# A change to a kernel

A Trainium2 kernel in raw Bass. Each change is traced through the code before it is run; then its result is given, and at the end why.

## The inputs

From the reference program:

~~~python
D_MODEL = 1024
BATCH = 1
SEQ = 512
DEPTH = 2
GRID_W = 64
D_MIX = D_MODEL
ATTN_WIDTH = D_MIX // 2
SSD_WIDTH = D_MIX - ATTN_WIDTH
HEAD_DIM = 64
N_Q_HEADS = ATTN_WIDTH // HEAD_DIM
N_KV_HEADS = 2
KV_WIDTH = N_KV_HEADS * HEAD_DIM
Q_BLOCK = 128
ROPE_THETA = 10000.0
ROPE_AXIS_DIM = HEAD_DIM // 2
SSD_HEAD_DIM = 64
SSD_HEADS = SSD_WIDTH // SSD_HEAD_DIM
SSD_GROUPS = 2
D_STATE = 128
D_CONV = 5
CONV_PAD = D_CONV // 2
CHUNK = 128
CONV_CH = SSD_WIDTH + 2 * SSD_GROUPS * D_STATE
DT_MIN = 0.001
DT_MAX = 0.1
D_IN_PROJ = ATTN_WIDTH + 2 * KV_WIDTH + SSD_WIDTH + CONV_CH + 2 * SSD_HEADS
D_FF = -(-8 * D_MODEL // (3 * 256)) * 256
EPS = 1e-6
DEPTH_2 = 1
HG_HEADS = 8
HG_HEAD_DIM = 128
HG_WIDTH = HG_HEADS * HG_HEAD_DIM
HG_CHUNK = 64
LRU_WIDTH = D_MODEL
LRU_HEADS = 8
LRU_HEAD_DIM = LRU_WIDTH // LRU_HEADS
LRU_CONV = 4
LRU_C = 8.0
CONV_WIDTH = D_MODEL
CONV_KERNEL = 31
N_BRANCH = 3
D_FF_2 = 2816
_first_inputs = second_inputs
_narrow_inputs = second_inputs
def setup_inputs(seed=0):
    out = dict(first_inputs(seed))
    for name, value in second_inputs(seed + 1).items():
        if name != "x":
            out[name + "_2"] = value
    return out
def setup_inputs(seed=0):
    import zlib
    import numpy as np
    out = dict(_drawn_inputs(seed))
    spreads = {}
    factors = {'q_norm_w': 8.0,
     'k_norm_w': 8.0,
     'cv_dw_b_2': 3.15,
     'cv_ln_g_2': 5.155,
     'cv_ln_b_2': 5.108}
    for name, (base, spread) in spreads.items():
        noise = np.random.default_rng([zlib.crc32(name.encode()), seed]).standard_normal(out[name].shape)
        drawn = base * np.exp(spread * noise) if base else spread * noise
        out[name] = __import__('jax').numpy.asarray(drawn.astype(out[name].dtype))
    for name, factor in factors.items():
        out[name] = (out[name] * factor).astype(out[name].dtype)
    return out
~~~

## The kernel

This version passes the check below. Parts that the changes do not touch are left out, as marked.

~~~python
import numpy as np
import concourse.bass as bass
from concourse import mybir
F32 = mybir.dt.float32
F32R = mybir.dt.float32r
U8 = mybir.dt.uint8
ALU = mybir.AluOpType
ACT = mybir.ActivationFunctionType
AX = mybir.AxisListType.X
P = 128
T = 512
D = 1024
DT = 8
FT = 22
NH = 8
CH = 4
RAW = 4
SPL = 4
LOOK = 3
SLOT = 1024
PARTS = (range(0, 11), range(11, 22))
PART = 11
DOWN = (((0, 6), (6, 5)), ((11, 6), (17, 5)))
SEVEN = range(4, FT, 2)
PRODUCTS = ((0, 0, True), (1, 0, True), (2, 0, True), (0, 1, False), (0, 0, False), (1, 0, False), (2, 0, False))
HALVES = (slice(0, T // 2), slice(T // 2, T))
LEVELS = (1, 2, 4, 8, 16, 32, 64)
LAST = len(LEVELS) + 2
TAPS = 31
MIX_PART = {"hf": 1024, "hq": 0, "hg": 3072, "ca": 6144, "cb": 7168}
MIX_ORDER = [(what, j + i) for j in range(0, 6, 2) for group in (("hf",), ("hq",), ("hg",), ("ca", "cb")) for i in range(2) for what in group]
MIX_ORDER += [(what, j) for group in (("hf", "hq", "hg"), ("ca", "cb")) for j in (6, 7) for what in group]
IN_ORDER = (4, 0, 10, 11, 12, 13, 14, 15, 1, 2, 3, 16, 17)
TOKEN_COLUMNS = np.concatenate([np.arange(768, 1280), np.arange(640, 768), np.arange(2304, 2320)])
WIDE = 400
RESCALED = ({(5, 3): 0, (6, 0): 2, (7, 1): 4, (7, 3): 6}, {(3, 2): 0, (5, 1): 2, (6, 0): 4, (7, 3): 6})
SPLIT_SUMS = (5, 7)
TINY = 2.0 ** -63
NORM_FFN = (1, 3, 5, 7)
ADD_FFN = (1, 3, 4, 6)
ADD_SCALE = (1.0, 1.0, 1.0, 1.0, 0.5, 1.0, 0.5)
AFTER_FFN = {2: 0, 5: 1, 6: 2, 8: 3}
AFTER_NORM = {1: 2, 3: 5, 5: 6, 7: 8}
TOKEN_NORM = (0, 2, 6)
GROUP = {
    **dict.fromkeys(["xT", "bT", "zT", "pT"], "turn"),
    **dict.fromkeys(["add", "hadd", "padd"], "add"),
    **dict.fromkeys(["uhi", "snap"], "uhi"),
    **dict.fromkeys(["gs", "dd", "ww", "cc"], "gs"),
    **dict.fromkeys(["scale", "ss", "sd", "tsum"], "scale"),
    **dict.fromkeys(["xscale", "hscale"], "xscale"),
    **dict.fromkeys(["sum", "hsum", "rmm", "romm", "cmm", "mean"], "ones"),
    **dict.fromkeys(["acc", "slo"], "acc"),
    **dict.fromkeys(["shi", "sq", "hsq", "rsq", "rosq", "csq", "sv"], "square"),
    **dict.fromkeys(["root", "hroot", "rroot", "roroot", "croot"], "rooted"),
    **dict.fromkeys(["hlo", "flo", "ylo", "yls", "sslo", "tlo"], "xlow"),
    **dict.fromkeys(["hhi", "fhi", "yhi", "yhs", "sshi", "thi"], "xhigh"),
}
def plan():
    s = []
    def fm(name, i, c0, rows=((0, DT),)):
        for r0, nr in rows:
            s.append((name, i, r0, nr, c0, P))
    def tm(name, i, c0):
        for r0 in range(0, DT, 2):
            s.append((name, i, r0, 2, c0, 512))
# ... lines 67 to 79 left out
    def ffn(a, b):
        for part, down in zip(PARTS, DOWN):
            for j in part:
                fm(a, 0, j * P)
                fm(a, 0, 2816 + j * P)
            for j in range(DT):
                fm(b, 0, j * P, down)
# ... lines 87 to 99 left out
    def branch(x):
        for j in range(8):
            fm(m, 0, 8192 + x * D + j * P)
            fm("w_branch_2", x, j * P)
# ... lines 104 to 126 left out
SIGNALS = (
# ... lines 128 to 137 left out
TIMES = {
# ... lines 139 to 157 left out
    "yhs": (("act", 1.0438),), "mu": (("act", 2.44),), "csq": (("act", 0.124),), "croot": (("act", 1.7419),),
    "cvsilu": (("act", 0.71467),), "low": (("dve", 1.23),), "ulo": (("dve", 0.80699),), "scale": (("dve", 1.192),),
    "hlo": (("dve", 0.39186),), "acc": (("dve", 0.38239),), "gs": (("dve", 1.005),), "mul": (("dve", 0.64242),),
    "flo": (("dve", 0.21674),), "add": (("dve", 2.5532),), "xscale": (("dve", 0.48202),), "conv": (("dve", 3.2),),
# ... lines 162 to 165 left out
    "gyb": (("dve", 2.0358),), "zout": (("dve", 0.35826),), "yz": (("act", 0.58785), ("dve", 0.93762),),
    "max": (("dve", 0.7),), "nrm": (("dve", 0.2),), "prs": (("act", 0.86353),), "yv": (("act", 0.37204), ("dve", 0.46663),),
    "hv": (("dve", 0.39296),), "cu": (("dve", 0.71489),), "rf": (("dve", 0.72479),), "tots": (("dve", 1.8794),),
    "up": (("dve", 0.46316),), "pick": (("dve", 0.38827),), "spread": (("act", 0.61122),), "half": (("act", 1.2432),),
# ... lines 170 to 173 left out
    "cc": (("dve", 0.95),), "sv": (("act", 1.4),), "ss": (("dve", 1.8),), "sd": (("dve", 1.25), ("act", 1.4)), "sshi": (("act", 1.03),),
    "sslo": (("dve", 1.23),), "tsum": (("dve", 3.0),), "thi": (("act", 1.03),), "tlo": (("dve", 1.23),), "padd": (("dve", 2.5532),), "hadd": (("dve", 0.48237),), "hsq": (("act", 0.63007),), "hsum": (("pe", 0.51453),),
    "hroot": (("act", 1.5269),), "hscale": (("dve", 0.75962),), "yls": (("dve", 0.24215),), "cen": (("dve", 1.2194),),
    "cscale": (("dve", 0.59131),),
}
DELAY = {"v": 0.38043, "zsilu": 0.77358, "pace1": 0.37491, "pace2": 6.0781, "turned": 0.81963, "sums": 0.30369, "ss": 1.401,
         "hsum": 0.075925, "picked": 0.55886, "lru": 5.6906, "sq": 0.27228, "third": 0.17664, "merged": 0.20081, "until": 0.087442}
MAIN_BANKS = (4, 6, 7)
HANDOVER = 0.17528
LOG_EXP = "natural_log_exp_and_others"
FUNCTIONS = {
# ... lines 185 to 189 left out
AHEAD = 1.409
PR_OF = [i % 3 if i < 8 else (3, 4, 2, 0, 1)[(i - 8) % 5] for i in range(4 * NH)]
PR_BEFORE = {i: max(k for k in range(i) if PR_OF[k] == PR_OF[i]) for i in range(4 * NH) if PR_OF[i] in PR_OF[:i]}
TOKEN_BLOCKS = (((0, 0), (1, 0), (2, 0), (3, 0)), ((0, 1), (0, 2), (0, 3), (1, 1)),
                ((1, 2), (1, 3), (2, 1), (3, 1)), ((2, 2), (3, 2), (2, 3), (3, 3)))
class Order:
    def __init__(self):
# ... lines 197 to 201 left out
        self.bank, self.after = {}, {}
# ... lines 203 to 205 left out
        self.used = 0
        self.slot_of, self.final, self.low, self.rhs, self.token = {}, {}, {}, {}, {}
        self.first, self.pair_of, self.product_end, self.products = {}, {}, {}, 0
        self.tokens = 0
        self.x = {}
        self.x_now = [("xload", j) for j in range(DT)]
        self.chains, self.filler, self.pace = [], [], 0.1
    def add(self, *step):
        group = GROUP.get(step[0], step[0])
        self.count[group] = self.n[step] = self.count.get(group, 0) + 1
        self.steps.append(step)
        t = self.now
        if FUNCTIONS.get(step[0], self.functions) != self.functions:
            self.functions = FUNCTIONS[step[0]]
            self.engine_end["act"] += 1.28
        for engine, us in TIMES.get(step[0], ()):
            t = self.engine_end[engine] = max(t, self.engine_end[engine]) + us
            if engine == "pe":
                self.now = t
            t += HANDOVER
        self.end[step] = t
        return step
    def take(self, key, ring="main"):
        self.run(lambda: any(b not in self.held for b in self.ring[ring]))
        b = min((b for b in self.ring[ring] if b not in self.held), key=lambda b: self.bank_end[b])
        self.held.add(b)
        self.bank[key], self.after[key] = b, self.emptied[b]
    def free(self, key, *evictions):
        b = self.bank[key]
        self.held.discard(b)
        self.emptied[b] = list(evictions)
        self.bank_end[b] = max(self.end[step] for _, step in evictions)
    def load(self):
        if self.next_load < len(self.slots):
            self.add("load", self.next_load)
            self.next_load += 1
    def advance(self, look=LOOK):
        while self.next_split < min(self.next_slot + look, self.used + SPL, len(self.slots)):
            k = self.next_split
            self.next_split += 1
            self.spawn(self.split(k, self.add("high", k)))
    def split(self, k, high):
        yield from self.until(high)
        self.low[k] = self.add("low", k)
        self.load()
    def slot(self, name, i, r0, c0):
        k = self.next_slot
        self.next_slot += 1
        s = self.slots[k]
        assert s[:3] + (s[4],) == (name, i, r0, c0), (s, name, i, r0, c0)
        self.advance()
        self.run(lambda: k in self.low)
        return k
    def release(self):
        self.used += 1
        self.advance()
    def spawn(self, chain):
        self.chains.append([self.now, chain])
    def resume(self, chain):
        got = next(chain[1], "end")
        if got == "end":
            self.chains = [c for c in self.chains if c is not chain]
        else:
            chain[0] = self.end[got] if isinstance(got, tuple) else self.now + got
    def beat(self):
        while any(c[0] <= self.now for c in self.chains):
            self.resume(min(self.chains, key=lambda c: c[0]))
            self.fill(self.now)
        self.fill(self.now)
    def fill(self, time):
        while self.filler and self.engine_end["dve"] <= time + AHEAD:
            got = next(self.filler[0], "end")
            if got == "end":
                self.filler.pop(0)
            elif got == "later":
                return
    def drain(self):
        while self.filler:
            got = next(self.filler[0], "end")
            if got == "end":
                self.filler.pop(0)
            elif got == "later":
                self.now += 0.5
    def run(self, ready=None):
        while self.chains and not (ready and ready()):
            chain = min(self.chains, key=lambda c: c[0])
            if chain[0] > self.now:
                self.fill(chain[0])
                self.now = max(self.now, chain[0])
            self.resume(chain)
    def until(self, *steps):
        while any(self.end.get(s, self.now + 1) > self.now for s in steps):
            yield 0.1
    def added(self, *steps):
        while any(s not in self.n for s in steps):
            yield 0.1
    def room(self, count=1, ring="side"):
        while sum(b not in self.held and self.bank_end[b] <= self.now for b in self.ring[ring]) < count:
            yield 0.1
    def product(self, p, rhs, name, i, c0, rows=((0, DT),)):
# ... lines 306 to 331 left out
    def product_tokens(self, p, rhs, name, i, c0, rescaled=None):
# ... lines 333 to 335 left out
        for r0 in range(0, DT, 2):
            k = self.slot(name, i, r0, c0)
            self.slot_of[p, r0] = k
            for c in range(CH):
                self.add("trow", p, r0, c)
                self.chunk(p, c)
                self.beat()
                if rescaled and (r0 // 2, c) in rescaled:
                    self.rescale(rhs[1], p, rescaled[r0 // 2, c])
        self.final[p] = k
    def chunk(self, p, c):
        if c == CH - 1:
            self.release()
        else:
            self.tokens += 1
            self.token[p, c] = self.tokens
    def tokens_taken(self, l):
        z, dt = ("z", l), self.add("dt", l)
        yield DELAY["v"]
        v = self.add("v", l)
        for c in (2, 3, 0, 1):
            yield DELAY["zsilu"]
            self.free((*z, c), ("act_zsilu", self.add("zsilu", l, c)))
            if c % 2:
                self.free((*z, "rest", c // 2), ("act_zsilu", ("zsilu", l, c)), ("act_v", v), ("act_dt", dt))
    def product_wide(self, p, rhs, name, i, c0, rescaled):
# ... lines 362 to 366 left out
        for r in range(DT):
            k = self.slot(name, i, r, c0)
            self.slot_of[p, r] = k
            early = r == 0 and p[1] == 0
            for c in range(CH if early else 0):
                self.add("zhigh", p, r, c)
# ... lines 373 to 379 left out
    def rescale(self, m, p, r0):
        self.run(lambda: ("root", m) in self.n)
        for j in (r0, r0 + 1):
            self.x["scale", m, j] = self.x_now[j]
            self.add("scale", m, j)
        for j in (r0, r0 + 1):
            self.after["hhi", m, j] = (p, j if (p, j) in self.slot_of else r0)
            self.add("hhi", m, j)
        for j in (r0, r0 + 1):
            self.add("hlo", m, j)
    def new_x(self, m, j):
        x = self.x_now[j]
        if m != 8:
            self.x["uhi", m, j] = self.x["ulo", m, j] = x
            self.add("uhi", m, j)
        self.x["sq", m, j] = x
        self.add("sq", m, j)
        if m != 8:
            self.add("ulo", m, j)
        if j > 0 and (m, j) != (8, DT - 1):
            self.add("acc", m, j)
    def sum_ahead(self):
        yield ("acc", 8, DT - 2)
        yield from self.room(2)
        self.take(("sum", 8, 0), "side")
        self.take(("sum", 8, 1), "side")
        self.add("sumx", 8)
# ... lines 407 to 422 left out
    def spill(self, i):
        self.x["spill", i] = list(self.x_now)
        self.add("spill", i)
    def restore(self, i):
        for j in range(DT):
            self.x_now[j] = self.add("back", i, j)
    def add_to_x(self, a, m, j):
        self.x["add", a, j] = self.x_now[j]
        self.x_now[j] = self.add("add", a, j)
        self.free(("out", a, j), ("dve_add", self.x_now[j]))
        self.new_x(m, j)
        if m == 8 and j == DT - 2:
            self.spawn(self.sum_ahead())
    def ffn(self, f, gate, up, down, i, up0):
        m = NORM_FFN[f]
        for pair in SEVEN:
            at_ = self.slots.index((gate, i, 0, DT, pair * P, P))
            self.pair_of[at_] = self.pair_of[at_ + 1] = (f, pair)
        self.x["sv", f] = list(self.x_now)
        self.advance(SPL)
        self.spawn(self.mean_square(m))
        self.product_group(("U", m), [(("gate", f, 0), gate, i, 0), (("up", f, 0), up, i, up0)])
# ... lines 445 to 447 left out
        for part, rows in zip(PARTS, DOWN):
            for j in part:
                if j + 1 in SEVEN:
                    self.spawn(self.weight_sums(f, j + 1))
                if j in SEVEN:
                    self.seven(f, gate, up, i, up0, j)
                else:
                    self.eight(f, gate, up, i, up0, j)
                self.add("fhi", f, j)
                self.add("flo", f, j)
                if m == 5 and 5 <= j < 5 + DT // 2:
                    self.run(lambda: ("sd", f) in self.n)
                    for t in (2 * j - 10, 2 * j - 9):
# ... lines 461 to 464 left out
            for j in range(DT):
                if part is not PARTS[-1]:
                    self.product(("part", f, j), ("F", f), down, i, j * P, rows)
                    self.x["padd", f, j] = self.x_now[j]
# ... lines 469 to 475 left out
    def eight(self, f, gate, up, i, up0, j):
        m = NORM_FFN[f]
        if j > 0:
            self.product(("gate", f, j), ("U", m), gate, i, j * P)
        self.free(("gate", f, j), ("dve_gs", self.add("gs", f, j)))
        self.add("silu", f, j)
        if j > 0:
            self.product(("up", f, j), ("U", m), up, i, up0 + j * P)
        self.free(("up", f, j), ("dve_mul", self.add("mul", f, j)))
    def seven(self, f, gate, up, i, up0, j):
        keys = ("seven", f, j, 0), ("seven", f, j, 1), ("seven", f, j, 2)
        for key in keys:
            self.take(key)
        slots = self.slot(gate, i, 0, j * P), self.slot(up, i, 0, up0 + j * P)
        self.slot_of["seven", f, j] = slots
        self.run(lambda: ("tlo", f, j, 1) in self.n)
        for u in range(7):
            for r in range(4):
                self.add("srow", f, j, u, r)
                if r == 3:
                    if u in (4, 6):
                        self.release()
                    else:
                        self.products += 1
                        self.product_end[f, j, u] = self.products
                self.beat()
            if u == 0 or u == 2:
                self.add("snap", f, j, u // 2)
            elif u == 1:
                self.add("dd", f, j)
            elif u == 5:
                self.add("ww", f, j)
                self.free(keys[0], ("dve_gs", self.add("gs", f, j)))
                self.add("silu", f, j)
        self.free(keys[1], ("dve_gs", ("gs", f, j)))
        self.free(keys[2], ("dve_gs", self.add("cc", f, j)))
        self.add("mul", f, j)
    def combined(self, f):
        yield self.add("sv", f)
        for k in range(4):
            if k < 3:
                done = self.add("ss", f, k)
            else:
                done = self.add("sd", f)
            yield done
            yield self.add("sshi", f, k)
            self.add("sslo", f, k)
    def weight_sums(self, f, j):
        yield from self.added(("sslo", f, 3))
        yield self.add("tsum", f, j)
        for k in range(2):
            self.add("thi", f, j, k)
        for k in range(2):
            yield ("thi", f, j, k)
            self.add("tlo", f, j, k)
    def last_tile(self, f, down, i, j):
        p = ("out", ADD_FFN[f], j)
        self.rhs[p] = ("F", f)
        self.take((*p, 0))
        self.take((*p, 1))
        for r0, nr in DOWN[-1]:
            k = self.slot(down, i, r0, j * P)
            for r in range(nr):
                self.slot_of[p, r0 + r] = (k, r, nr)
                self.add("hrow", p, r0 + r, 0)
                self.beat()
        self.final[p] = k
        self.spawn(self.last_half(0))
        for r in PARTS[-1]:
            _, i, nr = self.slot_of[p, r]
            self.add("hrow", p, r, 1)
            if i == nr - 1:
                self.release()
            self.beat()
        self.spawn(self.last_half(1))
    def last_half(self, h):
        self.add("hadd", h)
        yield self.add("hsq", h)
        yield from self.added(("sumx", 8))
        if h == 0:
            yield 1.6
        yield self.add("hsum", h)
        self.add("hroot", h)
        for j in range(DT):
            self.add("hscale", h, j)
            if j % 2:
                self.add("hstore", h, j - 1)
    def rotated(self, l, t):
        self.spawn(self.turned(l, t))
        if t > 0:
# ... lines 566 to 581 left out
    def turned(self, l, t):
        if t > 1:
            yield from self.added(("rope", l, t - 2))
        yield self.add("swap", l, t)
        yield DELAY["turned"]
        if t > 0:
            yield from self.added(("rope", l, t - 1))
        self.add("rcs", l, t)
    def head_chunk(self, l, i):
        if i >= 3:
            yield from self.added(("max", l, i - 1))
        yield self.add("max", l, i)
        if i >= 1:
            yield from self.added(("exp", l, i - 1))
# ... lines 596 to 628 left out
    def attention(self, l):
        yield from self.until(("v", l))
        for u in range(NH // 2 * CH):
            yield from self.until(("kdup", l), ("qlo", l, 1 + u // 4))
            if u >= 1:
                yield from self.added(("qk", l, u - 1))
            if u >= 2:
                yield from self.until(("exp", l, 2 * u - 3))
            while self.tokens_wait:
                yield 0.1
            self.spawn(self.pair_chunk(l, u))
            yield self.pace
    def conv(self, l, j):
        if j > 0:
            yield from self.added(("conv0", l, j - 1))
        yield self.add("conv0", l, j)
        if j > 0:
            yield from self.added(("conv", l, j - 1))
        done = self.add("conv", l, j)
        self.free(("xbc", l, j), ("dve_conv", done))
        if j % 2:
            yield done
            self.add("xsilu", l, j - 1)
            self.add("xsilu", l, j)
    def to_tokens(self, l):
# ... lines 654 to 657 left out
        for i in range(2):
            self.take(("xT", l, i), "side")
            last = self.add("xT", l, i)
        yield last
        self.free(("xT", l, 0), ("dve_xtd", self.add("xtd", l, 0)))
        self.free(("xT", l, 1), ("act_xta", self.add("xta", l, 1)))
# ... lines 664 to 723 left out
    def ssd_scores(self, l):
        yield from self.until(("xsilu", l, 7))
        for c in range(CH):
            if c > 0:
                yield from self.added(("w", l, c - 1, 1, 1))
            yield from self.room()
            self.take(("sc", l, c), "side")
            yield self.add("sc", l, c)
            self.free(("sc", l, c), ("dve_mask", self.add("mask", l, c)))
    def ssd_rows(self, l):
        for c in range(CH):
# ... lines 735 to 740 left out
            xc = self.add("xc", l, c)
            offs = [d for d in range(2) if (d, c) not in ((0, 0), (1, 3))]
            yield from self.until(*(("stadd", l, c - 1 if d == 0 else 2 - c, d) for d in offs))
            yield from self.room(len(offs) + 1)
# ... lines 745 to 783 left out
    def block1(self, l):
        self.add("tables", l)
        self.spill(l)
        self.advance(SPL)
        if l == 1:
            self.add("w45")
# ... lines 790 to 795 left out
        def raw(t, c0):
            self.product(("raw", l, t), ("H", 2 * l), "w_in", l, c0)
            taken(t)
        def taken(t):
            if t == 6:
                self.run(lambda: ("qlo", l, 0) in self.n)
            self.free(("raw", l, t), ("act_raw", self.add("raw", l, t)))
        self.ring.update(main=MAIN_BANKS, side=tuple(b for b in range(8) if b not in MAIN_BANKS))
        for chain in (self.to_tokens, self.ssd_states, self.attention):
            self.spawn(chain(l))
# ... lines 806 to 817 left out
        for chain in (self.ssd_decay, self.ssd_scores, self.ssd_rows):
            self.spawn(chain(l))
        self.run(lambda: ("yv", l, NH // 2 * CH - 1) in self.n and ("yb", l, CH - 1) in self.n)
        self.advance(SPL)
        self.product_group(("mixed", l), [(("out", 2 * l, j), "w_out", l, j * P) for j in range(CH)],
                           {DT - 4 + i: ("yz", l, i) for i in range(4)})
# ... lines 824 to 830 left out
        self.ffn(l, "w_gate", "w_up", "w_down", l, 0)
    def recurrences(self, *pair):
        for i in pair:
            yield from self.until(("fk", i))
            yield self.add("rf", i)
            self.add("tots", i)
        yield from self.until(*(("qsilu", i) for i in pair))
        for k in range(len(LEVELS) + 1):
            if k > 0:
                for i in pair:
                    up = self.add("up", i, k)
                yield up
            yield from self.room(len(pair))
            for i in pair:
                self.take(("lp", i, k), "side")
            for i in pair:
                last = self.add("lp", i, k)
                self.spawn(self.picked(i, k))
            yield last
        for i in pair:
            self.spawn(self.crossed(i))
    def crossed(self, j):
# ... lines 853 to 903 left out
    def all_taps(self):
        for j in range(0, 8, 2):
            while any(self.end.get(("cu", i), self.now + 1) > self.now for i in (j, j + 1)):
                yield "later"
            self.add("cv0", j)
            cv0 = self.add("cv0", j + 1)
            while self.end[cv0] > self.now:
                yield "later"
            for s in range(1, TAPS):
# ... lines 913 to 918 left out
    def conv_gate(self, j):
        if j >= 2:
            yield from self.added(("cu", j - 2))
        cbsig = self.add("cbsig", j)
        self.free(("cb", j), ("act_cbsig", cbsig))
        yield cbsig
        self.add("cu", j)
    def lru_in(self, j):
        self.spawn(self.gate_weights(j))
        self.product(("lx", j), ("H", 6), "w_in_mix_2", 0, 4096 + j * P)
        if j >= 2:
            self.run(lambda: ("xbt", j - 2) in self.n)
        self.free(("lx", j), ("act_lx", self.add("lx", j)))
        self.spawn(self.lru(j))
        self.product(("lg", j), ("H", 6), "w_in_mix_2", 0, 5120 + j * P)
        self.spawn(self.lru_gate(j))
    def lru_gate(self, j):
        if j >= 2:
            yield from self.added(("yl", j - 2))
        yield 0.0
        self.free(("lg", j), ("act_gelu", self.add("gelu", j)))
    def gate_weights(self, j):
        yield from self.added(("up", 6, LAST) if j < 2 else ("gates", j - 2))
        self.add("gwload", j)
# ... lines 943 to 996 left out
    def squared(self, j):
        yield DELAY["sq"] * j
        if j >= 1:
            yield from self.added(("cen", j - 1))
        if j >= 3:
            yield from self.added(("cacc", j - 2))
        yield self.add("cen", j)
        yield self.add("csq", j)
        if j > 0:
            if j > 1:
                yield from self.added(("cacc", j - 1))
            self.add("cacc", j)
    def third(self, j):
        yield DELAY["third"] * j
        yield self.add("cscale", j)
        if j > 0:
            yield from self.added(("cvsilu", j - 1))
        yield self.add("cvsilu", j)
        yield from self.added(("merge", 1, 7))
        if j > 0:
            yield from self.added(("yls", 2, j - 1))
        yield self.add("yhs", 2, j)
        self.add("yls", 2, j)
    def branch(self, x, j):
        self.product(("bg", x, j), ("H", 6), "w_in_mix_2", 0, 8192 + x * D + j * P)
        self.free(("bg", x, j), ("act_bsig", self.add("bsig", x, j)))
        if x == 0 and j == 0:
            self.run(lambda: ("ylo", 7) in self.n)
        self.product(("br", x, j), ("split", x) if x else ("heads",), "w_branch_2", x, j * P)
        self.spawn(self.merged(x, j))
    def merged(self, x, j):
        yield DELAY["merged"]
        if j > 0:
            yield from self.added(("merge", x, j - 1))
        self.free(("br", x, j), ("dve_merge", self.add("merge", x, j)))
    def block2(self):
# ... lines 1033 to 1037 left out
        self.add("masks")
        self.advance(SPL)
        self.spawn(self.mean_square(6))
        self.ring.update(main=(0, 1, 2, 3, 4, 5), side=(6, 7))
# ... lines 1042 to 1048 left out
        def first_gate(j):
            if j >= 2:
                yield from self.added(("far", j - 2))
            yield 0.0
            self.free(("hf", j), ("act_fk", self.add("fk", j)))
            if j >= 6:
                self.spawn(self.recurrences(j))
            elif j % 2:
                self.spawn(self.recurrences(j - 1, j))
        def queries(j):
            yield from self.added(("fk", j))
            self.free(("hq", j), ("act_qsilu", self.add("qsilu", j)))
        def last_gate(j):
            if j >= 2:
                yield from self.added(("ry", j - 2))
            yield 0.0
            self.free(("hg", j), ("act_gsilu", self.add("gsilu", j)))
        def conv_value(j):
            yield 0.0
            self.free(("ca", j), ("act_ca", self.add("ca", j)))
# ... lines 1069 to 1102 left out
    def whole(self):
# ... lines 1104 to 1109 left out
        for j in range(DT):
# ... lines 1111 to 1114 left out
            if j < SPL + 2:
                self.low[j] = self.add("low", j)
            if j > 0:
                self.add("sq", 0, j - 1)
# ... lines 1119 to 1131 left out
def build(nc, xkeep, stream, xin, vecs, consts, masks, limits, rope, hbias, gates, out):
# ... lines 1133 to 1136 left out
    K = 1024
    def sb(name, kib, shape, dt=F32):
        return nc.alloc_sbuf_tensor_at(name, [P] + shape, dt, offset=base + int(kib * K))
    def two_by_two(name, kib):
        flat = sb(name, kib, [4 * T + P])
        x = flat[:, 0:4 * T].rearrange("p (a w b) -> p w a b", a=2, w=2)
        return flat, x[:, 0], x[:, 1]
    X = sb("X", 0, [DT, T])
    WR = sb("WR", 16, [RAW, SLOT])
    WHI = sb("WHI", 32, [SPL, SLOT], F32R)
    WLO = sb("WLO", 48, [SPL, SLOT], F32R)
    CON = sb("CON", 64, [7, P])
    VEC = sb("VEC", 67.5, [nvec])
    MSK = sb("MSK", 71, [len(LEVELS), 64], U8)
    MSF = sb("MSF", 164, [len(LEVELS), 64])
    NEGB = sb("NEGB", 72, [8])
    OML = sb("OML", 72.0625, [8])
    LBV = sb("LBV", 72.125, [8])
    C8 = sb("C8", 72.1875, [8])
    SMT = sb("SMT", 72.25, [4, 8])
    QNS = sb("QNS", 72.5, [2])
    RSC = sb("RSC", 72.5625, [CH])
    W45 = sb("W45", 72.625, [DT])
    ACC = sb("ACC", 204, [T])
    SQF, SQ, HF = two_by_two("SQF", 74)
    SQH = sb("SQH", 74, [T], F32R)
    SQL = sb("SQL", 76, [T], F32R)
    CONR = (None, sb("ONR", 71.4375, [P], F32R))
    RS = sb("RS", 82, [T])
    HHI = sb("HHI", 84, [DT, T], F32R)
    HLO = sb("HLO", 100, [DT, T], F32R)
    YHI = sb("YHI", 116, [DT, T], F32R)
    YLO = sb("YLO", 132, [DT, T], F32R)
    FHI = sb("FHI", 116, [PART, T], F32R)
    FLO = sb("FLO", 138, [PART, T], F32R)
    SHI = sb("SHI", 160, [4, 4, 256], F32R)
    SLO = sb("SLO", 176, [4, 4, 256], F32R)
    THI = sb("THI", 192, [4, T], F32R)
    TLO = sb("TLO", 206, [4, T], F32R)
    WT = sb("WT", 200, [2, T]), sb("WT2", 214, [2, T])
    SV = sb("SV", 192, [4, 256])
    SUMS = sb("SUM1", 196, [4, 256]), sb("SUM2", 206, [4, 256]), sb("SUM4", 210, [4, 256]), sb("SUM3", 200, [4, 256])
    P1, Q5 = WT[0][:, 0, 0:256], WT[0][:, 0, 256:T]
    DD, WW = WT[0][:, 1, 0:256], WT[0][:, 1, 256:T]
    UP2 = WT[1][:, 0, :]
    RQ = sb("RQ", 0, [4, T])
    ROT = sb("ROT", 148, [2, T])
    COS = sb("COS", 152, [T])
    SIN = sb("SIN", 154, [T])
    Z = sb("Z", 156, [CH, T])
    XBC = sb("XBC", 164, [DT, T])
    QS = (sb("QS", 180, [4, T], F32R), sb("QS2", 207.5, [4, T], F32R))
    KDS = (sb("KDH", 188, [2, T], F32R), sb("KDL", 215.5, [2, T], F32R))
    V = sb("V", 192, [CH, P])
    PR = sb("PR", 194, [2, T])
    PT = sb("PT", 198, [2, 2, CH, P])
    NM = sb("NM", 206, [8])
    RSM = sb("RSM", 206.0625, [8])
    RIN = sb("RIN", 206.125, [8])
    DTR = sb("DTR", 206.25, [CH, 16])
    SGB = sb("SGB", 74, [4, T])
    RRS = sb("RRS", 82, [T])
    XST = XBC
    BT = sb("BT", 8, [CH, 256])
    XCD = sb("XCD", 12, [T])
    XCE = sb("XCE", 14, [T])
    MF = sb("MF", 206.5, [2, P])
    MB = sb("MB", 72.75, [2, P])
    STF = sb("STF", 124, [3, T])
    SD = sb("SD", 130, [7, CH, 16])
    STB = sb("STB", 140, [3, T])
    EX = sb("EX", 146, [5, CH, 16])
    DTE = sb("DTE", 147.25, [CH, 16])
    SS = sb("SS", 147.5, [2, 8])
    RUNA = sb("RUNA", 84, [4, T])
    RUNB = sb("RUNB", 148, [4, T])
    LIM = sb("LIM", 82, [4, P])
    DE = sb("DE", 92, [2, 4, 4, P])
    XCF = sb("XCF", 108, [T])
    XCB = sb("XCB", 110, [T])
    YAS = (sb("YA", 112, [T]), sb("YA2", 14, [T]))
    YTS = (sb("YT", 10, [T]), sb("YT2", 12, [T]))
    YBS = (sb("YB", 114, [T]), sb("YB2", 8, [T]))
    FB = sb("FB", 0, [2, T])
    QKF = sb("QKF", 4, [5 * T])
    QB, KB = (QKF[:, i * T:(i + 2) * T].rearrange("p (a b) -> p a b", a=2) for i in (0, 2))
    GB = sb("GB", 12, [2, T])
    YL = sb("YL", 0, [DT, T])
    GHA = sb("GHA", 156, [4, T])
    GHB = sb("GHB", 196, [4, T])
    MLO = sb("MLO", 148, [DT, T], F32R)
    MHI = sb("MHI", 164, [DT, T], F32R)
    CVA = sb("CVA", 148, [2, T])
    WARM = sb("WARM", 116, [T])
    SGA = sb("SGA", 152, [2, T])
    SAC = sb("SAC", 156, [2, CH, P])
    SAD = sb("SAD", 78, [2, CH, 64])
    TT = sb("TT", 160, [2, T])
    HB = sb("HB", 132, [D])
    CU = sb("CU", 164, [DT, T])
    VH = sb("VH", 180, [CH, D])
    MG = sb("MG", 180, [DT, T])
    SOF = sb("SOF", 204, [768])
    LX = sb("LX", 196, [2, T])
    GG = sb("GG", 200, [2, T])
    XBS = (sb("XB", 74, [T]), sb("XB2", 158, [T]))
    ROL = sb("ROL", 80, [T], F32R)
    GR = sb("GR", 76, [T])
    GI = sb("GI", 78, [T])
    GA = sb("GA", 80, [T])
    GT = sb("GT", 82, [T])
    GM = sb("GM", 156, [T])
    GW = sb("GW", 160, [2, 256])
    LMU = sb("LMU", 204, [T])
    PS = [nc.alloc_psum_tensor(f"PS{i}", [P, 512], F32) for i in range(8)]
    IDN, ONES, BONES, TRIF, TRIB, UP, LOW = (CON[:, i, :] for i in range(7))
    def vec(name, i=0, n=1):
        return VEC[:, at[name] + i:at[name] + i + n]
    S = {name: nc.alloc_semaphore(name) for name in SIGNALS}
    s_head, s_con, s_rope, s_hb, s_out, s_spill, s_lim, s_keys = (nc.alloc_semaphore(x) for x in ("s_head", "s_con", "s_rope", "s_hb", "s_out", "s_spill", "s_lim", "s_keys"))
    s_turn = [nc.alloc_semaphore(f"s_turn{i}") for i in range(2)]
    s_x = [nc.alloc_semaphore(f"s_x{i}") for i in range(DT)]
    s_back = [nc.alloc_semaphore(f"s_back{i}") for i in range(DT)]
    s_gw = [nc.alloc_semaphore(f"s_gw{i}") for i in range(2)]
    s_w = [nc.alloc_semaphore(f"s_w{i}") for i in range(RAW)]
    PRS = (PR[:, 0, :], PR[:, 1, :], SGB[:, 1, :], RQ[:, 3, :], RQ[:, 0, :])
    NORM_COLUMN = (at["nmix", 0], at["nffn", 0], at["nmix", 1], at["nffn", 1], at["fnorm"], at["nf1"], at["nmix2"], at["nf2"], at["nfin"])
# ... lines 1264 to 1266 left out
    def norm_weight(m, j):
        if m == 5:
            return W45[:, j:j + 1]
        return VEC[:, NORM_COLUMN[m] + j:NORM_COLUMN[m] + j + 1]
    def rooted(q, m):
        if m == 5:
            q.wait_ge(S["dve_root5"], 2)
        else:
            q.wait_ge(S["act_rooted"], n["root", m])
    def col(l, name, i=0, count=1):
        return VEC[:, at[name, l] + i:at[name, l] + i + count]
    def slot_tiles(k):
        part = slice(0, o.slots[k][3] * o.slots[k][5])
        return WR[:, k % RAW, part], WHI[:, k % SPL, part], WLO[:, k % SPL, part]
    def weights(k):
        size = o.slots[k][3] * o.slots[k][5]
        hi, lo = WHI[:, k % SPL, 0:size], WLO[:, k % SPL, 0:size]
        return (x.rearrange("p (r c) -> p r c", r=o.slots[k][3]) for x in (hi, lo))
    def combination(f, k):
        return SUMS[k][:, :, :].rearrange("p r t -> p (r t)")
    def block_weights(f, j, u):
        k_gate, k_up = o.slot_of["seven", f, j]
        if u in (0, 4):
            hi, lo = weights(k_gate)
            return hi[:, u:u + 4, :], lo[:, u:u + 4, :]
        if u == 6:
            hi, lo = weights(k_up)
            return hi[:, 4:8, :], lo[:, 4:8, :]
        i = {1: 1, 2: 0, 3: 3, 5: 2}[u]
        return (x[:, i, :].rearrange("p (r c) -> p r c", r=4) for x in (THI, TLO))
    def block_tokens(u, r):
        if u in (0, 4):
            return HHI[:, u + r, HALVES[0]], HLO[:, u + r, HALVES[0]]
        if u == 3:
            return HHI[:, 4 + r, HALVES[1]], HLO[:, 4 + r, HALVES[1]]
        i = {1: 1, 2: 0, 5: 3, 6: 2}[u]
        return SHI[:, i, r, :], SLO[:, i, r, :]
    def totals(j, h):
        if h == 1:
            return FB[:, j % 2, :]
        return TT[:, j % 2, T - 2 * T // h:T - T // h]
    def first_and_last(j, h):
        at_ = j % 2 * T + h
        x = QKF[:, at_:at_ + 2 * (2 * T - h)].rearrange("p (w x) -> p w x", w=2)[:, :, 0:T]
        return x.rearrange("p w (n z) -> p n w z", z=2 * h)[:, :, :, 0:h]
    def query(h):
        return QS[h // 4][:, h % 4, :]
    def halves(l, t):
        src = RQ[:, (2 + t) % 4, :]
        for i, half in enumerate((slice(0, 64), slice(64, P))):
            if t == 0:
                yield src[half, :], KDS[0][half, i, :], KDS[1][half, i, :]
            else:
                both = query(2 * t - 2 + i)
                yield src[half, :], both[half, :], both[64 - 64 * i:P - 64 * i, :]
    def heads_by(x, count=8, width=64):
        return x.unsqueeze(2).to_broadcast([P, count, width])
    def by_head(x):
        return x.rearrange("p (h d) -> p h d", h=8)
    def third_gate(j):
        return (GHA if j < 4 else GHB)[:, j % 4, :]
    class Waits:
        def __init__(self, engine):
            self.engine, self.passed = engine, {}
        def wait_ge(self, sem, value):
            if self.passed.get(id(sem), 0) < value:
                self.passed[id(sem)] = value
                self.engine.wait_ge(sem, value)
    def weights_split(q, k):
        q.wait_ge(S["dve_low"], n[o.low[k]])
    def emptied(q, key):
        for signal, step in o.after[key]:
            q.wait_ge(S[signal], n[step])
    def done(q, p):
        q.wait_ge(S["pe_slot"], o.final[p] + 1)
    def done_chunk(q, p, c):
        if c == CH - 1:
            q.wait_ge(S["pe_slot"], o.final[p] + 1)
        else:
            q.wait_ge(S["pe_token"], o.token[p, c])
    def x_ready(q, made):
        kind, i, *j = made if made[0] != "xload" else (made[0], 0, made[1])
        if kind == "padd":
            q.wait_ge(S["dve_add"], n[made])
        elif kind == "xload":
            q.wait_ge(s_x[j[0]], 16)
        elif kind == "back":
            q.wait_ge(s_back[j[0]], 16 * (i + 1))
        elif kind == "add":
            q.wait_ge(S["dve_add"], n[made])
        else:
            q.wait_ge(S["dve_xscale"], n[made])
    def tensor_engine(e):
        q = Waits(e)
        def transposes(key, sources, ident=IDN):
            out = PS[o.bank[key]]
            emptied(q, key)
            for i, src in enumerate(sources):
                t = e.transpose(out[:, i * P:(i + 1) * P], src, ident)
            return t
# ... lines 1367 to 1737 left out
    def scalar_engine(e):
        q = Waits(e)
        own = [0]
        def settle(instruction):
            own[0] += 1
            instruction.then_inc(S["act_own"], 1)
            q.wait_ge(S["act_own"], own[0])
        def inverse_root(dst, src, count, eps, signal):
            settle(e.activation(dst, src, ACT.Ln, bias=eps, scale=1.0 / count))
            e.activation(dst, dst, ACT.Exp, scale=-0.5).then_inc(S[signal], 1)
# ... lines 1748 to 1750 left out
        for step in o.steps:
# ... lines 1752 to 1756 left out
            if kind == "high":
                k, = a
                raw, hi, lo = slot_tiles(k)
                q.wait_ge(s_w[k % RAW], 16 * (k // RAW + 1))
                if k >= SPL:
                    q.wait_ge(S["pe_slot"], k - SPL + 1)
# ... lines 1763 to 1782 left out
            elif kind == "thi":
                f, j, k = a
                q.wait_ge(S["dve_scale"], n["tsum", f, j])
                if j - 2 in SEVEN:
                    q.wait_ge(S["pe_slot"], o.slot_of["seven", f, j - 2][1] + 1)
# ... lines 1788 to 1800 left out
            elif kind == "sq":
                m, j = a
                x_ready(q, o.x[step])
                if m in AFTER_FFN:
                    q.wait_ge(S["dve_mul"], n["mul", AFTER_FFN[m], FT - 1])
                if m == 6:
                    q.wait_ge(S["dve_xscale"], n["xscale", 4, DT - 1])
# ... lines 1808 to 1847 left out
            elif kind == "hroot":
                h, = a
                q.wait_ge(S["pe_ones"], n["hsum", h])
                q.wait_ge(S["dve_xlow"], n["flo", 3, FT - 1])
                inverse_root(HF[:, 1, HALVES[h]], PS[o.bank["sum", 8, h]][:, HALVES[h]], D, vec("eps"), "act_rooted")
            elif kind == "hhi":
# ... lines 1854 to 1917 left out
            elif kind == "qhi":
# ... lines 1919 to 1922 left out
                for src, high, low in halves(l, t):
                    last = e.copy(high, src)
                last.then_inc(S["act_qhigh"], 1)
            elif kind == "xta":
                l, b = a
# ... lines 1928 to 1979 left out
            elif kind == "exp":
                l, i = a
                k = i % 8
                q.wait_ge(S["dve_max"], n["max", l, i])
                if i in PR_BEFORE:
                    q.wait_ge(S["pe_turn"], n["pT", l, PR_BEFORE[i]])
# ... lines 1986 to 2184 left out
    def vector_engine(e):
# ... lines 2186 to 2188 left out
        def settle(instruction):
            own[0] += 1
            instruction.then_inc(S["dve_own"], 1)
            q.wait_ge(S["dve_own"], own[0])
        q.wait_ge(s_head, 16)
        for step in o.steps:
# ... lines 2195 to 2227 left out
            elif kind == "tsum":
# ... lines 2229 to 2231 left out
                for k in (k_gate, k_up):
                    q.wait_ge(s_w[k % RAW], 16 * (k // RAW + 1))
                if j - 2 in SEVEN:
                    q.wait_ge(S["dve_mul"], n["mul", f, j - 2])
# ... lines 2236 to 2436 left out
            elif kind == "qlo":
                l, t = a
                q.wait_ge(S["act_qhigh"], n["qhi", l, t])
                for src, high, low in halves(l, t):
                    last = e.tensor_tensor(low, src, high.bitcast(F32), ALU.subtract)
                last.then_inc(S["dve_qlow"], 1)
            elif kind == "xtd":
                l, b = a
                q.wait_ge(S["pe_turn"], n["xT", l, 1])
                e.tensor_copy(XST[:, 0, :], PS[o.bank["xT", l, b]][:, :]).then_inc(S["dve_xtd"], 1)
            elif kind == "dta":
# ... lines 2448 to 2450 left out
                settle(e.tensor_scalar(sd[0], x0, -1.0, None, ALU.mult))
                e.tensor_tensor(sd[0], sd[0], x0, ALU.max).then_inc(S["dve_chain"], 1)
                q.wait_ge(S["act_chain"], 3 * l + 1)
                e.tensor_scalar(sd[2], sd[1], 1.0, None, ALU.add).then_inc(S["dve_chain"], 1)
# ... lines 2455 to 2528 left out
            elif kind == "goff":
                l, c, d = a
                YA, YB = YAS[c % 2], YBS[c % 2]
# ... lines 2532 to 2537 left out
            elif kind == "gyb":
                l, c = a
                YA = YAS[c % 2]
# ... lines 2541 to 2544 left out
            elif kind == "zout":
                l, c = a
                YA = YAS[c % 2]
# ... lines 2548 to 2557 left out
            elif kind == "max":
# ... lines 2559 to 2561 left out
                if i >= 8:
                    q.wait_ge(S["act_exp"], n["exp", l, i - 8])
                e.tensor_reduce(NM[:, k:k + 1], PS[o.bank["qk", l, i]][:, :], AX, ALU.max, negate=True).then_inc(S["dve_max"], 1)
            elif kind == "nrm":
                l, u = a
# ... lines 2567 to 2575 left out
            elif kind == "small":
# ... lines 2577 to 2585 left out
                settle(e.tensor_scalar(s[0], lam, -1.0, None, ALU.mult))
                e.tensor_tensor(s[1], s[0], lam, ALU.max).then_inc(S["dve_chain"], 1)
                q.wait_ge(S["act_chain"], 8)
                e.tensor_scalar(s[2], s[1], 1.0, None, ALU.add).then_inc(S["dve_chain"], 1)
# ... lines 2590 to 2676 left out
            elif kind == "xbt":
                j, = a
                q.wait_ge(S["act_xb0"], n["xb0", j])
                XB = XBS[j % 2]
# ... lines 2681 to 2747 left out
    def gpsimd_engine(e):
        q = Waits(e)
        for step in o.steps:
# ... lines 2751 to 2767 left out
            elif kind == "ya":
                l, c = a
                YA = YAS[c % 2]
# ... lines 2771 to 2785 left out
    def sync_engine(e):
        q = Waits(e)
        e.dma_start(VEC[:, 0:DT], vecs[:, 0:DT]).then_inc(s_head, 16)
        for step in o.steps:
# ... lines 2790 to 2796 left out
            elif kind == "load":
                k, = a
                if k >= RAW:
                    q.wait_ge(S["dve_low"], n[o.low[k - RAW]])
                    if k - RAW in o.pair_of:
                        q.wait_ge(S["dve_scale"], n[("tsum", *o.pair_of[k - RAW])])
                size = o.slots[k][3] * o.slots[k][5]
                src = stream[offset[k]:offset[k] + P * size].rearrange("(p n) -> p n", p=P)
                e.dma_start(WR[:, k % RAW, 0:size], src).then_inc(s_w[k % RAW], 16)
            elif kind == "tables":
                l, = a
# ... lines 2808 to 2847 left out
PAIRED = np.concatenate([np.arange(16) + k for k in (0, 32, 16, 48)])
# ... lines 2849 to 2871 left out
def kernel(**inputs):
# ... lines 2873 to 2888 left out
    def put(key, v):
        v = v.reshape(-1, P).T
        vecs[:, at[key]:at[key] + v.shape[1]] = v
    def rows(key, v):
        v = v.reshape(1, -1)
        vecs[:, at[key]:at[key] + v.shape[1]] = np.broadcast_to(v, (P, v.shape[1]))
# ... lines 2895 to 2921 left out
    for name, v in (("stream", stream), ("xin", xin), ("vecs", vecs), ("consts", consts), ("masks", masks), ("limits", limits),
                    ("rope", rope), ("hbias", hbias), ("gates", gates)):
        arrays[f"in_{name}"] = v
        args.append(nc.dram_tensor(f"in_{name}", v.shape, _mybir.dt.from_np(v.dtype), kind="ExternalInput").ap())
    out = nc.dram_tensor("out_0", (P, DT * T), _mybir.dt.float32, kind="ExternalOutput").ap()
    xkeep = nc.dram_tensor("xkeep", (P, DT * T), _mybir.dt.float32, kind="Internal").ap()
# ... lines 2928 to 2932 left out
~~~

## The check

Each version is built for the chip and then run in the instruction-level simulator with its race detector on. The run must end, and the outputs must be finite and agree with the reference within bounds. A version can fail by a data race, a semaphore race, a deadlock, NaN or inf, wrong values, a read of memory that it has not written, or a refusal by the build. The simulator fills memory that was never written with NaN and refuses most reads of bytes that still belong to an earlier tile.

## Change 1, to the kernel above

~~~diff
--- before.py
+++ after.py
@@ -21,7 +21,7 @@
 PARTS = (range(0, 11), range(11, 22))
 PART = 11
 DOWN = (((0, 6), (6, 5)), ((11, 6), (17, 5)))
-SEVEN = range(4, FT, 2)
+SEVEN = range(5, FT, 2)
 PRODUCTS = ((0, 0, True), (1, 0, True), (2, 0, True), (0, 1, False), (0, 0, False), (1, 0, False), (2, 0, False))
 HALVES = (slice(0, T // 2), slice(T // 2, T))
 LEVELS = (1, 2, 4, 8, 16, 32, 64)
@@ -242,8 +242,12 @@
     def advance(self, look=LOOK):
         while self.next_split < min(self.next_slot + look, self.used + SPL, len(self.slots)):
             k = self.next_split
+            if k - RAW in self.pair_of and not self.summed(self.pair_of[k - RAW]):
+                break
             self.next_split += 1
             self.spawn(self.split(k, self.add("high", k)))
+    def summed(self, pair):
+        return ("tsum", *pair) in self.n
     def split(self, k, high):
         yield from self.until(high)
         self.low[k] = self.add("low", k)
@@ -523,6 +527,7 @@
     def weight_sums(self, f, j):
         yield from self.added(("sslo", f, 3))
         yield self.add("tsum", f, j)
+        self.advance()
         for k in range(2):
             self.add("thi", f, j, k)
         for k in range(2):
~~~

### Trace

1. Hunks in order.
   - `SEVEN` moves from 4, 6, ..., 20 to 5, 7, ..., 21. It selects which FFN tiles use `seven`, the keys in `pair_of`, the spawn of `weight_sums`, and the `j - 2 in SEVEN` waits on `dve_mul` and `pe_slot`.
   - `advance` stops before splitting slot k while slot k-4 belongs to a pair whose `tsum` step has not been added. This touches the order of high/low/load steps for WR, WHI and WLO.
   - `summed` is a lookup in `self.n`.
   - `weight_sums` calls `self.advance()` after adding `tsum`.

2. Count and indices. Both ranges hold 9 tiles. `PARTS` is 0..10 and 11..21. Tile 0 stays in `eight`, which is where `j > 0` matters. `slots.index((gate, i, 0, DT, pair * P, P))` finds a gate slot, and `plan` puts the up slot of the same tile right after it, so `at_ + 1` is right.

3. Can the new `break` starve the generator? Let g5 be gate slot 5; tile 7's gate slot is g5+4, whose k-RAW is g5. In `seven(5)`, after both `slot` calls, used is g5, so `used + SPL` = g5+4 and splitting stops below g5+4 anyway. Then `self.run(lambda: ("tlo", f, j, 1) in self.n)` requires `tsum` 5. Splits g5+4 and later come after it. Slots g5..g5+3 look back at tile 3 and 4 slots, which are not in `pair_of`. No starvation here.

4. Ordinary trip, tile 5. `weight_sums(f, 5)` is spawned at the start of j=4, whose gate slot is g5-2. `tsum` reads raw slots g5 and g5+1. Their loads wait for `dve_low` of slots g5-4 and g5-3, tile 3's weights. Both were split before tile 3's products were added, so those lows precede `tsum` on the vector queue. The wait on `s_w` can be met.

5. Trip across the part boundary. The old even tiles had sums spawned at odd j: 10 at 9, 12 at 11. None crossed. Now j=10 gives `if j + 1 in SEVEN`, 11 in `SEVEN`, so `weight_sums(f, 11)` is spawned in part 0. What separates tile 10 from tile 11 in the stream? `plan` emits, after each part's gates and ups, `for j in range(DT): fm(b, 0, j * P, down)`, and `DOWN[0]` has two row groups: 8 * 2 = 16 slots. With tile 10 at slots G and G+1, down takes G+2..G+17, and tile 11 sits at G+18 and G+19.

6. When is `tsum` 11 added? The chain starts with `self.added(("sslo", f, 3))`. That step was added before `seven` 5 could get its `tlo`, long before j=10. So the chain adds `tsum` the first time it is resumed, which the beats or waits of tile 10's products do. At that time `next_split` is bounded by `next_slot + look` and `used + SPL`. While tile 10 runs, used is at most G+2, so nothing from G+6 on is split. Could the chain be delayed past all 16 down slots? It has no other condition before `tsum`, and `beat` resumes every chain whose time is at most now. No.

7. The machine's view. Vector at `tsum` executes `for k in (k_gate, k_up): q.wait_ge(s_w[k % RAW], 16 * (k // RAW + 1))`, k_gate = G+18. The sync engine issues that load only after `q.wait_ge(S["dve_low"], n[o.low[k - RAW]])`, that is, the low of slot G+14. Loads are also added one per low in `split`, in slot order. The low of G+14 is a vector step added later than `tsum` 11, since G+14 was not split then. The Trainium skill's PSUM page states that the VectorE queue is strict FIFO; it cannot pass the blocked `tsum`.

8. Is there an earlier value that satisfies `s_w`? The threshold is the exact count for load G+18; earlier loads to that buffer give 16 less. A cycle follows: `tsum` 11 needs load G+18, which needs low G+14, which sits behind `tsum` 11.

9. Does the new guard or `advance()` help? The guard only delays splits of slots four after a pair; it does not delay `tsum`. The call in `weight_sums` runs after `tsum` is added, so any high or low it spawns lies later still.

10. Remaining places. At tile 21 `AFTER_FFN` waits on `("mul", f, FT - 1)`, which `seven` also adds, last in its tile. `tsum` 21 is spawned at j=20 with adjacent slots and resembles step 4. Lines of `ffn`, `product` and the start of the `tsum` branch are left out; the printed loop, plan and waits suffice. No earlier race shows: tiles 5, 7 and 9 keep the two-tile spacing that the `j - 2` waits cover.

11. Forecast: the first FFN is expected to stop at tile 10 of part 0, on every schedule, with vector waiting for tile 11's raw weights and sync waiting for a later vector step. Nothing certain precedes this deadlock.

Verdict before the run: it deadlocks (chance of passing: 3 in 100).

### Result

The version deadlocked.

~~~text
DeadlockException: Deadlock detected!
simulate(): machine quiescent with 36 timeline(s) still parked — deadlock:
  core 0 I-17661: parked on SemWait { wait: SyncWait { sync_type: semaphore, id: 255, ant_name: Some("s_w3"), wait_mode: sem_ge_imm, wait_value: Some(272), wait_reg: None }, receive_overhead_ns: 11 }
  core 0 I-23388: parked on SemWait { wait: SyncWait { sync_type: semaphore, id: 156, ant_name: Some("dve_gs"), wait_mode: sem_ge_imm, wait_value: Some(20), wait_reg: None }, receive_overhead_ns: 8 }
  core 0 I-26573: parked on SemWait { wait: SyncWait { sync_type: semaphore, id: 145, ant_name: Some("dve_add"), wait_mode: sem_ge_imm, wait_value: Some(17), wait_reg: None }, receive_overhead_ns: 8 }
  core 0 I-322: parked on SemWait { wait: SyncWait { sync_type: semaphore, id: 160, ant_name: Some("dve_low"), wait_mode: sem_ge_imm, wait_value: Some(53), wait_reg: None }, receive_overhead_ns: 0 }
  core 0 I-3577: parked on SemWait { wait: SyncWait { sync_type: semaphore, id: 160, ant_name: Some("dve_low"), wait_mode: sem_ge_imm, wait_value: Some(53), wait_reg: None }, receive_overhead_ns: 29 }
[cut]
~~~

## Trying a fix

Steps 7 and 8 found it: `s_w3` at 272 is `16 * (k // RAW + 1)` for slot 67, likely tile 11's gate. `dve_gs` 20 is tile 10's `gs`, so the vector queue likely stands before it; `dve_low` 53 is a low behind `tsum`.

~~~diff
--- before.py
+++ after.py
@@ -452,5 +452,7 @@
         for part, rows in zip(PARTS, DOWN):
             for j in part:
-                if j + 1 in SEVEN:
+                if j == part[0] and j in SEVEN:
+                    self.spawn(self.weight_sums(f, j))
+                if j + 1 in part and j + 1 in SEVEN:
                     self.spawn(self.weight_sums(f, j + 1))
                 if j in SEVEN:
~~~

Tile 11's sums now start after the 16 down slots of the first part, so the lows that its two loads await precede `tsum` on the vector queue. `seven` still waits for `tlo`, and splitting stops at `used + SPL`, four slots past the gate. Every tile of `SEVEN` is spawned once. The remaining risk is a left-out wait or buffer choice that assumes even tiles, or that tile 21 is an ordinary one; a pass is likelier. Chance of passing: 77 in 100.

The patched version passed the check.

The pass confirms that `tsum` 11 had been placed too early, and that no second fault stops the check; the patched version was not run on a chip. The patch cures the fault and keeps `SEVEN`, the guard and the `advance` call. It gives up starting tile 11's sums ahead of that tile. No run tested the guard or the `advance` call alone. The slot and tile readings lean on left-out lines of `plan`, as the try's likely allows.

## Why change 1 failed

The deciding rule is in-order issue plus the code's waits: a step that blocks on a load must come after every low which that load, or an earlier load on the sync queue, waits for. The order comes from the vector queue, which the Trainium skill gives as strict FIFO, so a chip would hang too; not run. Before the change the even `SEVEN` kept each spawn and its tile within one part, with no down slots between them.

The trace in hindsight. The forecast was right. Steps 5 to 8 decided it, and they hold. Step 7's cycle through the low of G+14, slot 63, is real; sync halts sooner, at load 56, on the low of slot 52, G+3. Step 5's adjacency of gate and up slots and its down order stand in the printed `ffn` of `plan`, but for the first FFN they, like the absolute slot numbers, rest on its left-out lines. Step 10 named no second fault, and the patched version met none.

To carry over. When a change shifts which tiles get a prefetched read of raw weights, count the stream slots between the tile that spawns the read and the tile it serves, part boundaries included, and check that every buffer-freeing step which runs on the reading engine, and which its load or an earlier load on the same queue needs, comes before the read there.
